# A change to a kernel

A Trainium2 kernel in raw Bass. Each change is traced through the code before it is run; then its result is given, and at the end why.

## The inputs

From the reference program:

~~~python
D_MODEL = 1024
BATCH = 1
SEQ = 1024
DEPTH = 2
GRID_W = 64
Q_BLOCK = 128
HEAD_DIM = 64
EPS = 1e-6
ROPE_THETA = 10000.0
A_HEADS = 8
A_KV_HEADS = 2
A_GROUPS = A_HEADS // A_KV_HEADS
A_Q = A_HEADS * HEAD_DIM
A_KV = A_KV_HEADS * HEAD_DIM
A_OUT = A_Q
B_HEADS = 8
B_NOPE = 64
B_ROPE = 32
B_V = 64
B_Q_LORA = 256
B_KV_LORA = 128
B_OUT = B_HEADS * B_V
C_HEADS = 16
C_KV_HEADS = 4
C_GROUPS = C_HEADS // C_KV_HEADS
C_Q = C_HEADS * HEAD_DIM
C_KV = C_KV_HEADS * HEAD_DIM
WINDOW = 128
EVEN_IN = A_Q + 2 * A_KV + A_OUT + B_Q_LORA + B_KV_LORA + B_ROPE + B_OUT
EVEN_MIX = A_OUT + B_OUT
ODD_IN = C_Q + 2 * C_KV + C_Q
ODD_MIX = C_Q
N_EVEN = (DEPTH + 1) // 2
N_ODD = DEPTH // 2
DEPTH_2 = 1
CHUNK = 64
D_MIX = D_MODEL
D_LRU = D_MIX // 2
LRU_BLOCKS = 8
LRU_BLOCK = D_LRU // LRU_BLOCKS
CONV_WIDTH = 4
LRU_C = 8.0
GLA_HEADS = 4
GLA_DV = (D_MIX - D_LRU) // GLA_HEADS
GLA_DK = GLA_DV // 2
GLA_K = GLA_HEADS * GLA_DK
GLA_V = GLA_HEADS * GLA_DV
GATE_RANK = 16
GATE_TAU = 16.0
def setup_inputs(seed=0):
    out = dict(first_inputs(seed))
    for name, value in second_inputs(seed + 1).items():
        if name != "x":
            out[name + "_2"] = value
    return out
def setup_inputs(seed=0):
    import zlib
    import numpy as np
    out = dict(_drawn_inputs(seed))
    spreads = {}
    factors = {'norm_w': 8.0,
     'a_q_norm': 8.0,
     'a_k_norm': 8.0,
     'b_q_lora_norm': 8.0,
     'b_kv_lora_norm': 8.0,
     'c_sink': 8.0,
     'norm1_2': 2.899,
     'lru_ba_2': 36.326,
     'lru_bi_2': 32.542,
     'gla_b_alpha_2': 8.0,
     'gla_norm_2': 6.818,
     'norm2_2': 4.29,
     'final_norm_2': 7.767,
     'conv_b_2': 3.217}
    for name, (base, spread) in spreads.items():
        noise = np.random.default_rng([zlib.crc32(name.encode()), seed]).standard_normal(out[name].shape)
        drawn = base * np.exp(spread * noise) if base else spread * noise
        out[name] = __import__('jax').numpy.asarray(drawn.astype(out[name].dtype))
    for name, factor in factors.items():
        out[name] = (out[name] * factor).astype(out[name].dtype)
    return out
~~~

## The kernel

This version passes the check below. Parts that the changes do not touch are left out, as marked.

~~~python
from contextlib import ExitStack
import numpy as np
import concourse.bass as bass
from concourse import mybir
F32 = mybir.dt.float32
F32R = mybir.dt.float32r
ALU = mybir.AluOpType
ACT = mybir.ActivationFunctionType
AX_X = mybir.AxisListType.X
P = 128
SEQ = 1024
DM = 1024
# ... lines 13 to 15 left out
HD = 64
# ... lines 17 to 19 left out
A_HEADS, A_KV = 8, 2
B_HEADS, B_NOPE, B_ROPE = 8, 64, 32
# ... lines 22 to 30 left out
E_Q, E_K, E_V, E_GA, E_CQ, E_CKV, E_KR, E_GB = 0, 512, 640, 768, 1280, 1536, 1664, 1696
O_Q, O_K, O_V, O_G = 0, 1024, 1280, 1536
S_LX, S_LG, S_Q, S_K, S_V, S_G, S_Z = 0, 512, 1024, 1280, 1536, 2048, 2560
def shape_constants():
    f = np.float32
# ... lines 36 to 51 stand in the diff
    row, col = tok // GRID_W, tok % GRID_W
    ar, ac = angles(row, HD // 2), angles(col, HD // 2)
    a64 = np.concatenate([ar, ar, ac, ac])
    ang_a = np.concatenate([a64, a64])
    at = angles(tok, B_ROPE)
    ang_b = np.tile(np.concatenate([at, at]), (4, 1))
    rel = np.arange(WIN)[None, :] - P - np.arange(P)[:, None]
    away = np.where(np.abs(rel) <= P, -np.abs(rel), -1e30).astype(f)
# ... lines 60 to 68 stand in the diff
        at += v.shape[1]
    return np.ascontiguousarray(np.concatenate([v.astype(f) for v in parts.values()], 1)), where
class Signal:
    def __init__(self, sem, known):
        self.sem, self.known, self.n, self.values = sem, known, 0, {}
    def up(self, *key, by=1):
        self.n += by
        self.values[key] = self.n
        return self.sem, by
    def landed(self, *key):
        return self.up(*key, by=16)
    def at(self, *key):
        return self.sem, (1 if self.known is None else self.known[key])
# ... lines 82 to 88 left out
    def up(self, *key):
        return self.chain.up(self.name, *key)
    def at(self, *key):
        return self.chain.at(self.name, *key)
def rows(i, n=P):
    return slice(i * n, (i + 1) * n)
def halves(h):
    return slice(h * HALF, (h + 1) * HALF)
def build(nc, d, where, known):
    pe, act, dve, pool, sp = nc.tensor, nc.scalar, nc.vector, nc.gpsimd, nc.sync
    ctx = ExitStack()
    signals = {}
    def signal(name):
        signals[name] = Signal(ctx.enter_context(nc.semaphore(name)), known[name] if known else None)
        return signals[name]
    BASE = 16512
    def place(name, kb, shape, dt=F32):
        return nc.alloc_sbuf_tensor_at(name, shape, dt, offset=BASE + int(kb * 1024))
    def const(name):
        a, n = where[name]
        return d["consts"][:, a:a + n]
    ps = ctx.enter_context(nc.psum_tensor("ps", [P, 8, HALF], F32))
    def pair(b, r=slice(0, P)):
        return ps[r, b:b + 2, :].rearrange("p b n -> p (b n)")
# ... lines 113 to 153 left out
    def cols(w, c0, m=P):
        v = w.rearrange("(k p) n -> p k n", p=P)
        return lambda dst: [(dst, v[:, :, c0:c0 + m])]
# ... lines 157 to 163 left out
    ev_act, ev_dve = signal("ev_act"), signal("ev_dve")
    def evicted(t):
        return (ev_act if tiles[t].gone == "act" else ev_dve).at(t)
    def sp_weights(t):
# ... lines 168 to 170 left out
        for dst, src in tiles[t].pieces(raw):
            sp.dma_start(dst, src).then_inc(*w_loaded[t % 2].landed(t))
# ... lines 173 to 185 left out
    def pe_feature(t, k, high, low):
# ... lines 187 to 192 left out
        for n, (wt, x) in enumerate(((wh, high), (wh, low), (wl, high))):
            for h in range(2):
                last = pe.matmul(ps[0:w.m, 2 * s + h, :], wt[:, k, :], x[:, k, halves(h)],
# ... lines 196 to 214 left out
    def act_evict(t, dst, func=ACT.Copy, scale=1.0):
        act.wait_ge(*w_used.at(t))
        act.activation(dst, pair(2 * (t % 2), slice(0, tiles[t].m)), func, scale=scale).then_inc(*ev_act.up(t))
# ... lines 218 to 220 left out
    EVEN_KR = tile(cols(even_in, E_KR, B_ROPE), m=B_ROPE)
    QK_ORDER = (4, 0, 1, 2, 3)
    EVEN_QK = [tile(cols(even_in, E_Q + i * P)) for i in QK_ORDER]
    EVEN_GATES = [tile(cols(even_in, c0 + i * P)) for i in range(4) for c0 in (E_GA, E_GB)]
    EVEN_PROJ = EVEN_LAT + [EVEN_V, EVEN_KR] + EVEN_QK + EVEN_GATES
    uq = d["b_w_uq"][0].rearrange("(k p) (h e) -> p k h e", p=P, e=B_NOPE + B_ROPE)
# ... lines 227 to 236 left out
    B_PARTS = [("n", 0), ("k", 0), ("r", 0), ("r", 1), ("n", 1), ("k", 1), ("n", 2), ("k", 2), ("n", 3), ("k", 3)]
    uk = d["b_w_uk"][0].rearrange("c h e -> c (h e)")
    B_PROJ = [tile(cols(uk, i * P), kt=1) if part == "k" else tile((nope if part == "n" else ropes)(i), kt=2)
# ... lines 240 to 265 left out
    def act_last_square(n, h, buffer=None, gain=1.0, made=sq_made, summed=sq_summed, at=FIRST):
        buffer, f = buffer or at.sq, DT - 1
        act.wait_ge(*summed.at(n, f - 2))
        act.activation(buffer[:, f % 2, halves(h)], at.x[:, f, halves(h)], ACT.Square, scale=gain).then_inc(*made.up(n, f, h))
    def dve_add_last_square(n, h, buffer=SQX, made=sq_made, summed=sq_summed):
# ... lines 271 to 273 left out
        dve.tensor_tensor(buffer[:, 2, halves(h)], buffer[:, 2, halves(h)], buffer[:, f % 2, halves(h)], ALU.add).then_inc(
# ... lines 275 to 277 left out
    def dve_add_square(n, f, buffer=SQX, made=sq_made, summed=sq_summed):
        dve.wait_ge(*made.at(n, f))
        dve.wait_ge(*summed.at(n, f - 1))
        dve.tensor_tensor(buffer[:, 2, :], buffer[:, 2, :], buffer[:, f % 2, :], ALU.add).then_inc(*summed.up(n, f))
# ... lines 282 to 295 left out
    def dve_inverse_root(n, sums, out):
        dve.tensor_scalar(MS[:, :], sums, 1.0 / DM, EPS, ALU.mult, ALU.add).then_inc(*ms_made.up(n))
        dve.wait_ge(*sr_made.at(n))
        dve.reciprocal(out[:, :], SR[:, :]).then_inc(*rc_made.up(n))
    def dve_spread(n, rc, at=FIRST, spot=None):
# ... lines 301 to 305 left out
    def pe_spread(n, at=FIRST, spot=None, bank=6):
# ... lines 307 to 313 left out
    def dve_normalize(n, gain, shift, turned=None, at=FIRST):
        dve.wait_ge(*spread_turned.at(turned or n))
        for f in range(DT + 1):
# ... lines 317 to 321 left out
            if f:
                p = f - 1
                dve.wait_ge(*n_high.at(n, p))
                dve.scalar_tensor_tensor(at.low[:, p, :], T1[:, p % 2, :], shift[:, p:p + 1] if shift is not None else 0.0,
                                         at.high[:, p, :].bitcast(F32), ALU.add, ALU.subtract).then_inc(*n_low.up(n, p))
    def act_normalize(n, shift, beside={}, at=FIRST):
        for f in range(DT):
# ... lines 329 to 331 left out
            act.activation(at.high[:, f, :], T1[:, f % 2, :], ACT.Identity,
                           bias=shift[:, f:f + 1] if shift is not None else 0.0).then_inc(*n_high.up(n, f))
# ... lines 334 to 341 left out
    def dve_last_residual(t, gate=None, at=FIRST):
        f = DT - 1
        dve.wait_ge(*w_used.at(t))
        for h in range(2):
            dve.scalar_tensor_tensor(at.x[:, f, halves(h)], ps[:, 2 * (t % 2) + h, :], gate[:, f:f + 1] if gate is not None else 1.0,
                                     at.x[:, f, halves(h)], ALU.mult, ALU.add).then_inc(*(ev_dve.up(t) if h else ev_dve.up(t, 0)))
    def dve_residual(t, f, gate=None, at=FIRST):
        dve.wait_ge(*w_used.at(t))
        dve.scalar_tensor_tensor(at.x[:, f, :], pair(2 * (t % 2)), gate[:, f:f + 1] if gate is not None else 1.0, at.x[:, f, :],
                                 ALU.mult, ALU.add).then_inc(*ev_dve.up(t))
# ... lines 352 to 381 left out
        for name, src, n in of:
# ... lines 383 to 399 left out
    mk_used, mk_summed, mod_made = signal("mk_used"), signal("mk_summed"), signal("mod_made")
    MOD_PARTS = [(0, 2), (1, 0), (1, 1), (1, 2)]
    def sp_mod_rows(n):
        (layer, part), k = MOD_PARTS[n // DT], n % DT
        if n >= 2:
            sp.wait_ge(*mk_used.at(n - 2))
        sp.dma_start(MKW[:, n % 2, :], d["ada_w"][layer, rows(k), part * DM:(part + 1) * DM]).then_inc(*mk_loaded[n % 2].landed(n))
    def dve_mod_rows(n):
# ... lines 408 to 410 left out
        if k:
            dve.wait_ge(*mk_used.at(n - 1))
            dve.scalar_tensor_tensor(MKA[:, :], w, c, MKA[:, :], ALU.mult, ALU.add).then_inc(*mk_used.up(n))
# ... lines 414 to 417 left out
    def pe_mod_sums(m):
        pe.wait_ge(*mk_used.at(DT * m + DT - 1))
        if m:
            pe.wait_ge(*mod_made.at("part", m - 1))
# ... lines 422 to 424 left out
    def dve_mod_part(m):
        layer, part = MOD_PARTS[m]
        c = slice(24 * layer + 8 * part, 24 * layer + 8 * part + 8)
        dve.wait_ge(*mk_summed.at(m))
        dve.tensor_tensor(MOD[:, c], ps[:, 6, 0:DT], col["ada_b"][:, c], ALU.add).then_inc(*mod_made.up("part", m))
        if part == 1:
            dve.wait_ge(*mod_made.at("part", m))
            dve_mod_gain(layer)
    def dve_mod_gain(layer):
        dve.scalar_tensor_tensor(GS[:, layer, :], MOD[:, 24 * layer + 8:24 * layer + 16], 1.0,
                                 col["norm_w"][:, 8 * layer:8 * layer + 8], ALU.add, ALU.mult).then_inc(
            *mod_made.up(layer, "gain"))
        dve.wait_ge(*mod_made.at(layer, "gain"))
    def sp_start():
        sp.dma_start(IDENT[:, :], const("ident")).then_inc(*ident_in.landed())
        for i in range(2):
            sp.dma_start(XIN[:, 4 * i:4 * i + 4, :], d["x"][0].rearrange("(t p) n -> p t n", p=P)[:, 4 * i:4 * i + 4, :]).then_inc(
                *x_in[i].landed())
        sp.wait_ge(*packs_clear.at())
        for i, (dst, src) in enumerate(packs):
            sp.dma_start(dst, src).then_inc(*packs_in.landed(i))
        for k in range(DT):
            if k >= 4:
                sp.wait_ge(*awk_used.at(k - 4))
            sp.dma_start(AWK[:, k % 4, :], d["ada_w"][0, rows(k), 0:2 * DM]).then_inc(*awk_loaded[k % 4].landed(k))
# ... lines 450 to 486 left out
    def dve_row_block(k):
# ... lines 488 to 493 left out
        elif k < DT - 1:
            dve.scalar_tensor_tensor(ACK[:, :], w, c, ACK[:, :], ALU.mult, ALU.add).then_inc(*awk_used.up(k))
        else:
            for half in range(2):
                n = slice(half * DM, (half + 1) * DM)
                dve.scalar_tensor_tensor(ACK[:, n], w[:, n], c, ACK[:, n], ALU.mult, ALU.add).then_inc(*awk_used.up(k, half))
# ... lines 500 to 502 left out
    def dve_start():
# ... lines 504 to 513 left out
        dve.tensor_scalar(MS[:, :], S1[:, :], 1.0 / DM, EPS, ALU.mult, ALU.add).then_inc(*ms_made.up(0))
# ... lines 515 to 527 left out
        dve.tensor_tensor(MOD[:, 0:16], ps[:, 4, 0:16], col["ada_b"][:, 0:16], ALU.add).then_inc(*mod_made.up(0, "sum", "first"))
        dve.wait_ge(*mod_made.at(0, "sum", "first"))
        dve_mod_gain(0)
    def dve_modulate():
        for f in range(DT + 1):
            if f < DT and f % 2:
# ... lines 534 to 536 left out
                dve.tensor_scalar(T1[:, f % 2, :], XN[:, f, :], GS[:, 0, f:f + 1], MOD[:, f:f + 1], ALU.mult,
                                  ALU.add).then_inc(*n_scaled.up(0, f))
# ... lines 539 to 545 left out
    def act_modulate():
        act.wait_ge(*mod_made.at(0, "gain"))
# ... lines 548 to 557 left out
            act.activation(HH[:, f, :], T1[:, f % 2, :], ACT.Copy).then_inc(*n_high.up(0, f))
    QKA = place("QKA", 47, [P, 5, SEQ])
    VA = place("VA", 67, [P, TT, P])
    KRS = place("KRS", 71, [P, SEQ], F32R)
# ... lines 562 to 568 stand in the diff
    CKH, CKL = place("CKH", 23, [P, 1, SEQ], F32R), place("CKL", 27, [P, 1, SEQ], F32R)
# ... lines 570 to 575 stand in the diff
    va_turned, va_copied, krs_high, krs_low = signal("va_turned"), signal("va_copied"), signal("krs_high"), signal("krs_low")
    lat_summed, lat_turned = signal("lat_pe").steps("summed", "turned")
    lat_copied, lat_sr, lat_high = signal("lat_act").steps("copied", "sr", "high")
    lat_ms, lat_rc, lat_spread, lat_scaled, lat_low = signal("lat_dve").steps("ms", "rc", "spread", "scaled", "low")
    qk_gains = signal("qk_gains")
    KR = -1
# ... lines 582 to 587 stand in the diff
        sp_weights(EVEN_PROJ[2])
        sp.wait_ge(*x_copied.at(DT - 1))
        sp.dma_start(d["spill"], X[:, :, :]).then_inc(*x_spilled.landed(0))
        for j, t in enumerate(EVEN_PROJ):
            if 0 < j < len(EVEN_PROJ) - 2:
                sp_weights(t + 2)
# ... lines 594 to 604 stand in the diff
        g = (G if G is not None else RG0)[rows_, (r + 1) % 2, :]
        act.wait_ge(*w_used.at(t))
        if not square:
            act.activation(g, pair(2 * (t % 2), rows_), ACT.Copy, scale=gain).then_inc(*ev_act.up(t))
# ... lines 609 to 620 stand in the diff
        return last
    def pe_rope_turn(r):
        pe.wait_ge(*rope_spread.at(r))
        for n in range(TT):
            last = pe.transpose(pair(4)[:, rows(n)], RWD[:, rows(n)], IDENT[:, :])
        last.then_inc(*rope_turned.up(r))
    def dve_rope_norm(r):
        ms, sr, rc = (SMR[:, j, :] for j in range(3))
        dve.tensor_scalar(ms, ps[:, 4, 0:2 * TT], 1.0 / HD, EPS, ALU.mult, ALU.add).then_inc(*rope_ms.up(r))
# ... lines 630 to 632 left out
        dve.tensor_copy(RWD[:, :].rearrange("p (w n) -> p w n", n=HD),
                        rc.unsqueeze(2).to_broadcast([P, 2 * TT, HD])).then_inc(*rope_spread.up(r))
    def act_rope_root(r):
        act.wait_ge(*rope_ms.at(r))
# ... lines 637 to 643 stand in the diff
    def dve_rope_scale(r):
        dve.wait_ge(*rope_turned.at(r))
        dve.wait_ge(*rope_added.at(r))
        q = QKA[:, QK_ORDER[r], :]
        dve.tensor_tensor(q, q, pair(4), ALU.mult).then_inc(*rope_done.up(r))
    def pe_latent_sums(c):
        pe.wait_ge(*ev_act.at(EVEN_LAT[c]))
# ... lines 651 to 658 left out
    def pe_even_proj():
        def beside(j, k):
            r = j - 7
            if k == 1 and 0 <= r < 5:
                if r:
# ... lines 664 to 673 stand in the diff
            if j > 1:
                pe_tile(t, HH, HL, beside=lambda k: beside(j, k))
# ... lines 676 to 700 stand in the diff
        act.activation(LAT[:, c, :], pair(2 * (t % 2)), ACT.Copy).then_inc(*lat_copied.up(c))
        act.activation(SQ2[:, c, :], pair(2 * (t % 2)), ACT.Square).then_inc(*ev_act.up(t))
    def act_latent_roots():
        for n in range(2):
            act.wait_ge(*lat_ms.at(n))
            act.activation(SML[:, n, 1, :], SML[:, n, 0, :], ACT.Sqrt).then_inc(*lat_sr.up(n))
    def act_latent_highs():
        for j, hi in enumerate((CQH[:, 0, :], CQH[:, 1, :], CKH[:, 0, :])):
            act.wait_ge(*lat_scaled.at(j))
            act.activation(hi, LAT[:, j, :], ACT.Copy).then_inc(*lat_high.up(j))
    def act_even_proj():
# ... lines 712 to 714 left out
        for j, t in enumerate(EVEN_PROJ):
# ... lines 716 to 730 left out
            elif j == 17:
                act.wait_ge(*mk_summed.at(3))
                act_a_key(0)
                act_query(A, 0, 0)
                act_query(A, 0, 1)
# ... lines 736 to 741 left out
            elif j == 4:
                act_rope_copy(t, KR, 1.0, slice(0, B_ROPE), square=False)
            elif j < 10:
                r = j - 5
                if r:
                    act.wait_ge(*rope_added.at(r - 2))
                act_rope_copy(t, r, QKG[:, QK_ORDER[r]:QK_ORDER[r] + 1])
            else:
                i = j - 10
                act.wait_ge(*(rope_added.at(3) if i < 2 else rope_done.at(4)))
# ... lines 752 to 755 left out
    def dve_latent_sums():
# ... lines 757 to 759 left out
        dve.tensor_tensor(S1[:, :], ps[:, 4, 0:TT], S1[:, :], ALU.add).then_inc(*lat_ms.up("both"))
        dve.wait_ge(*lat_ms.at("both"))
        dve.tensor_scalar(SML[:, 0, 0, :], S1[:, :], 1.0 / B_QL, EPS, ALU.mult, ALU.add).then_inc(*lat_ms.up(0))
        dve.wait_ge(*lat_summed.at(2))
        dve.tensor_scalar(SML[:, 1, 0, :], ps[:, 6, 0:TT], 1.0 / B_KVL, EPS, ALU.mult, ALU.add).then_inc(*lat_ms.up(1))
# ... lines 765 to 770 left out
    def dve_latents():
        for j, (hi, lo, gain) in enumerate(((CQH[:, 0, :], CQL[:, 0, :], col["q_lora"][:, 0:1]),
# ... lines 773 to 776 left out
            dve.scalar_tensor_tensor(LAT[:, j, :], LAT[:, j, :], gain, pair(4 + 2 * (j // 2)), ALU.mult,
                                     ALU.mult).then_inc(*lat_scaled.up(j))
        for j, (hi, lo) in enumerate(((CQH[:, 0, :], CQL[:, 0, :]), (CQH[:, 1, :], CQL[:, 1, :]), (CKH[:, 0, :], CKL[:, 0, :]))):
            dve.wait_ge(*lat_high.at(j))
            dve.tensor_tensor(lo, LAT[:, j, :], hi.bitcast(F32), ALU.subtract).then_inc(*lat_low.up(j))
    def dve_even_proj():
        dve_modulate()
        dve.tensor_scalar(QKG[:, 0:4], col["a_q_norm"].to_broadcast([P, 4]), HD ** -0.5, None, ALU.mult)
# ... lines 785 to 791 stand in the diff
        for j in range(6, len(EVEN_PROJ)):
            r = j - 7
            if 1 <= r < 6:
                dve_rope_scale(r - 1)
            if 0 <= r < 5:
# ... lines 797 to 802 stand in the diff
                    dve.wait_ge(*krs_high.at(i))
                    dve.tensor_tensor(KRS[64 + 32 * i:96 + 32 * i, :], KRR[0:32, :], KRS[0:32, :].bitcast(F32),
                                      ALU.subtract).then_inc(*krs_low.up(i))
            for n in MOD_ROWS.get(j, ()):
# ... lines 807 to 812 left out
        for piece in range(2):
            rest_query(dve, A, 0, piece)
# ... lines 815 to 817 left out
    t_done, h_out, l_out, pv_done, ot_done, o2_done = (signal("t_done"), signal("h_out"), signal("l_out"),
                                                       signal("pv_done"), signal("ot_done"), signal("o2_done"))
# ... lines 820 to 828 left out
    N = A_HEADS * TT
# ... lines 830 to 833 left out
    A = Dense()
    A.QD1, A.QD2 = two("A_QD1", 3, 192, [P, SEQ]), two("A_QD2", 7, 196, [P, SEQ])
    A.VS = two("A_VS", 75, 200, [P, TT, P])
    A.KS = two("A_KS", 11, 31, [P, SEQ])
    A.OT, A.O2 = place("A_OT", 188, [P, 2, 2 * P]), place("A_O2", 190, [P, 2, 2 * P])
    A.PR = place("A_PR", 143.5, [P, 3, SEQ])
    A.PTH = [place("A_PTH0", 155.5, [P, TT, 2 * P], F32R), place("A_PTH1", 163.5, [P, TT, 2 * P], F32R)]
    A.PTL = [place("A_PTL0", 171.5, [P, TT, 2 * P], F32R), place("A_PTL1", 179.5, [P, TT, 2 * P], F32R)]
    A.RID = place("A_RID", 187.5, [P, 2, HD])
    A.tag = "A"
    A.q = lambda h: QKA[rows(h % 2, HD), h // 2, :]
    A.mix = lambda h: h // 2
    A.passes = lambda h: ((A.QD1[h % 2], A.KS[h // 4]), (A.QD2[h % 2], A.KS[h // 4]))
    A.v_of = lambda h: h // 4
    A.v_first = lambda h: h % 4 == 0
    A.values = lambda h: VA[:, :, rows(h // 4, HD)]
    B = Dense()
    QN, KN, QR = place("QN", 143.5, [P, 4, SEQ]), place("KN", 159.5, [P, 4, SEQ]), place("QR", 175.5, [P, 2, SEQ])
    VB = place("VB", 47, [P, TT, B_HEADS * HD])
    B.QD1, B.QD2 = two("B_QD1", 3, 15, [P, SEQ]), two("B_QD2", 7, 19, [P, SEQ])
    B.VS = two("B_VS", 35, 39, [P, TT, P])
    B.KS, B.QRS = two("B_KS", 11, 23, [P, SEQ]), two("B_QRS", 31, 27, [P, SEQ])
    B.OT, B.O2 = place("B_OT", 43, [P, 2, 2 * P]), place("B_O2", 45, [P, 2, 2 * P])
    B.PR = place("B_PR", 183.5, [P, 3, SEQ])
    B.PTH = [place("B_PTH0", 119.5, [P, TT, 2 * P], F32R), place("B_PTH1", 127.5, [P, TT, 2 * P], F32R)]
    B.PTL = [place("B_PTL0", 135.5, [P, TT, 2 * P], F32R), place("B_PTL1", 195.5, [P, TT, 2 * P], F32R)]
    B.RID = place("B_RID", 203.5, [P, 2, HD])
    B.tag = "B"
    B.q = lambda h: QN[rows(h % 2, HD), h // 2, :]
    B.mix = lambda h: 4 + h // 2
    B.passes = lambda h: ((B.QD1[h % 2], B.KS[h % 2]), (B.QD2[h % 2], B.KS[h % 2]), (B.QRS[h % 2], KRS))
    B.v_of = lambda h: h % 2
    B.v_first = lambda h: True
    B.values = lambda h: VB[:, :, rows(h, HD)]
# ... lines 868 to 870 left out
    def act_query(D, h, piece):
# ... lines 872 to 878 left out
        else:
            src, at = QR[rows(h % 4, 32), h // 4, :], rope_parts_of(h)[piece - 3]
            act.activation(D.QRS[h % 2][at:at + 32, :], src, ACT.Copy).then_inc(*r_high.up(g, h, piece - 3))
    def rest_query(eng, D, h, piece):
# ... lines 883 to 892 left out
        else:
            src, parts = QR[rows(h % 4, 32), h // 4, :], rope_parts_of(h)
            at = parts[piece - 1]
            eng.wait_ge(*r_high.at(g, h, 1))
            eng.tensor_tensor(D.QRS[h % 2][at:at + 32, :], src, D.QRS[h % 2][parts[0]:parts[0] + 32, :].bitcast(F32),
# ... lines 898 to 907 left out
    def pe_dense(D):
        g = D.tag
        for s in range(N + 4):
            if s < N:
# ... lines 912 to 921 left out
                for n, (qs, ks) in enumerate(passes):
                    for j in range(2):
                        last = pe.matmul(ps[:, b + j, :], qs[:, rows(q)], ks[:, halves(j)], start=(n == 0),
                                         stop=(n == len(passes) - 1))
                last.then_inc(*s_done.up(g, s))
            if 2 <= s < N + 2:
# ... lines 928 to 935 left out
            if s >= 4:
                p = s - 3 - s % 2
                pg, h = p // 2, p // 8
                if s % 2 == 0:
# ... lines 940 to 942 left out
                    if pg >= 2:
                        pe.wait_ge(*o2_done.at(g, pg - 2))
# ... lines 945 to 953 left out
    def dve_dense(D):
        g = D.tag
        for s in range(N + 6):
            if s < N:
# ... lines 958 to 960 left out
            if 2 <= s < N + 2:
# ... lines 962 to 964 left out
                for j in range(2):
                    dve.wait_ge(*h_out.at(g, p, j))
                    at = (slice(0, P), slice(4 * j, 4 * j + 4), rows(p % 2))
                    dve.tensor_tensor(D.PTL[p // 2 % 2][at], ps[:, 4 + j, :].rearrange("p (k n) -> p k n", k=4),
                                      D.PTH[p // 2 % 2][at].bitcast(F32), ALU.subtract).then_inc(*l_out.up(g, p, j))
            if 3 <= s < N + 2 and s % 2 == 1:
                pg = (s - 3) // 2
                c = slice(2 * (pg % 2), 2 * (pg % 2) + 2)
# ... lines 973 to 976 left out
            if s >= 7 and s % 2 == 1:
# ... lines 978 to 986 left out
                dve.tensor_tensor(D.O2[o, pg % 2, :], ps[0:HD, 6 + pg % 2, 0:2 * P], D.OT[o, pg % 2, :],
                                  ALU.add).then_inc(*o2_done.up(g, pg))
    def act_dense(D, beside=None):
        g = D.tag
        for s in range(N + 6):
            c = slice(s % 4, s % 4 + 1)
            if 2 <= s < N + 2:
# ... lines 994 to 1000 left out
            if s < N:
# ... lines 1002 to 1006 left out
            if s >= 6 and s % 2 == 0:
                pg = (s - 5) // 2
                act.wait_ge(*pv_done.at(g, pg))
                if pg >= 2:
                    act.wait_ge(*o2_done.at(g, pg - 2))
# ... lines 1012 to 1020 left out
    def pool_dense(D, beside=None):
        g = D.tag
        pool_values(D, 0)
        for s in range(N + 6):
            if 3 <= s < N + 2 and s % 2 == 1:
# ... lines 1026 to 1032 left out
            if s >= 7 and s % 2 == 1:
# ... lines 1034 to 1038 left out
                pool.wait_ge(*o2_done.at(g, pg))
# ... lines 1040 to 1055 left out
    def act_a_key(g):
# ... lines 1057 to 1059 left out
        act.activation(A.KS[g][rows(g, HD), :], QKA[rows(g, HD), 4, :], ACT.Copy).then_inc(*k_high.up("A", g))
    def dve_a_key(g):
        dve.wait_ge(*k_high.at("A", g))
        dve.tensor_tensor(A.KS[g][rows(1 - g, HD), :], QKA[rows(g, HD), 4, :], A.KS[g][rows(g, HD), :].bitcast(F32),
                          ALU.subtract).then_inc(*first_lows[1].up("A", g))
    def act_attention_a():
        def beside(s):
            if s in (16, 18):
                act_high(B_PROJ[(s - 16) // 2])
# ... lines 1069 to 1071 left out
        act_dense(A, beside)
    def dve_attention_a():
        dve_dense(A)
    def pe_attention_a():
        pe.wait_ge(*first_lows[1].at("A", 0))
        pe.wait_ge(*ev_act.at(EVEN_PROJ[-1]))
        pe_dense(A)
    def pool_attention_a():
        pool.wait_ge(*va_copied.at())
        def beside(s):
            if s in (18, 20):
                t = B_PROJ[(s - 18) // 2]
                pool_in_turn()
                pool_low(t)
                pool.wait_ge(*w_low.at(t))
            elif s == 22:
                pool.wait_ge(*uv_high.at())
                pool_in_turn()
# ... lines 1090 to 1096 stand in the diff
        for t in B_PROJ[:2]:
# ... lines 1098 to 1105 stand in the diff
        else:
            pe.wait_ge(*l_out.at("A", N - 1, t))
        for n, (c, w) in enumerate(((CKH, UVH), (CKL, UVH), (CKH, UVL))):
            last = pe.matmul(ps[:, 4 + t % 2, :], c[:, 0, rows(t)], w[:, :], start=(n == 0), stop=(n == 2))
        last.then_inc(*vb_done.up(t))
    def pe_b_proj():
        pe.wait_ge(*e_done.at("A", N - 1))
        pe.wait_ge(*uv_low.at())
# ... lines 1114 to 1126 stand in the diff
    def act_b_proj():
        for i, t in enumerate(B_PROJ):
            part, n = B_PARTS[i]
            if 1 <= i < len(B_PROJ) - 1:
                act_high(t + 1)
            if part == "n":
                act_evict(t, QN[:, n, :], scale=B_SCALE)
            elif part == "r":
                act_rope_copy(t, n, B_SCALE, square=False, G=BG)
# ... lines 1136 to 1146 left out
            if i == 7:
                act.wait_ge(*rope_added.at("B0"))
                act.wait_ge(*mixed.at("A", N // 2 - 1))
                act_query(B, 0, 3)
                act_query(B, 0, 4)
    def pool_b_proj():
        pool_in_turn()
        for t in B_PROJ[2:]:
            pool_low(t)
    def dve_b_proj():
        for piece in range(3):
# ... lines 1158 to 1170 stand in the diff
        def beside(s):
            if s == 16:
                act_high(EVEN_OUT[0])
        act_dense(B, beside)
    def dve_attention_b():
        dve_dense(B)
    def pe_attention_b():
        pe.wait_ge(*vb_copied.at(TT - 1))
        pe.wait_ge(*ev_act.at(B_PROJ[-1]))
        pe_dense(B)
    def pool_attention_b():
        pool.wait_ge(*vb_copied.at(TT - 1))
        pool.wait_ge(*w_used.at(B_PROJ[-1]))
# ... lines 1184 to 1189 left out
    def sp_even_out():
        sp.wait_ge(*rope_added.at("B1"))
        sp_weights(EVEN_OUT[0])
        sp.wait_ge(*mixed.at("B", N // 2 - 1))
        sp_weights(EVEN_OUT[1])
        sp.dma_start(X[:, :, :], d["spill"]).then_inc(*x_back.landed(0))
        for t in EVEN_OUT[2:]:
            sp_weights(t)
    def pe_even_out():
        pe.wait_ge(*e_done.at("B", N - 1))
# ... lines 1200 to 1207 left out
    def act_even_out():
        act.wait_ge(*mixed.at("B", N // 2 - 1))
# ... lines 1210 to 1216 left out
    def dve_even_out():
        dve.wait_ge(*mixed.at("B", N // 2 - 1))
# ... lines 1219 to 1240 left out
    def sp_odd_proj():
# ... lines 1242 to 1244 left out
        sp.dma_start(d["spill"], X[:, :, :]).then_inc(*x_spilled.landed(1))
        for i, t in enumerate(ODD_PROJ[3:]):
            sp_weights(t)
            if i == 0:
                sp.dma_start(AWAY[:, :], const("away")).then_inc(*c_tables.landed(0))
                sp.dma_start(SLOPE[:, :], const("slopes")).then_inc(*c_tables.landed(1))
                sp.dma_start(SINK[:, :], d["c_sink"][0:1, :].to_broadcast([P, C_HEADS])).then_inc(*c_tables.landed(2))
    def pe_odd_proj():
        pe_two_tiles(ODD_PROJ[0], ODD_PROJ[1], HH, HL, lambda k: n_low.at(1, k))
        for i, t in enumerate(ODD_PROJ):
            if i >= 2:
                pe_tile(t, HH, HL)
            if 4 <= i < 6:
                f = i - 4
                pe.wait_ge(*ev_act.at(ODD_KV[2 + f]))
# ... lines 1260 to 1301 left out
    def dve_odd_proj():
# ... lines 1303 to 1305 left out
        dve.tensor_scalar(SP8[:, 2, :], SP8[:, 1, :], 2.0, None, ALU.add).then_inc(*soft.up("two"))
# ... lines 1307 to 1314 left out
        for k in range(terms - 1, -1, -1):
# ... lines 1316 to 1318 left out
            dve.tensor_scalar(SP8[:, 6, :], SP8[:, 6, :], 1.0 / (2 * k + 1), None, ALU.add).then_inc(*soft.up("sum", k))
# ... lines 1320 to 1323 left out
        dve.scalar_tensor_tensor(SP8[:, 7, :], SP8[:, 6, :], 2.0, SP8[:, 7, :], ALU.mult, ALU.add).then_inc(*soft.up("plus"))
# ... lines 1325 to 1419 left out
    def pe_attention_c():
        pe.wait_ge(*vc_copied.at(1))
        pe.wait_ge(*ev_act.at(ODD_PROJ[-2]))
        for u in range(NU + 4):
            if u < NU:
                pe_c_scores(u)
            if u == 1:
                pe.wait_ge(*ev_act.at(ODD_PROJ[-1]))
# ... lines 1428 to 1614 left out
    def sp_odd_out():
# ... lines 1616 to 1619 left out
        sp.dma_start(X[:, :, :], d["spill"]).then_inc(*x_back.landed(1))
# ... lines 1621 to 1652 left out
    def dve_odd_out():
# ... lines 1654 to 1669 left out
        dve.tensor_scalar(RC2[:, :], ps[:, 4, 0:TT], EPS / DM, EPS * EPS, ALU.mult, ALU.add).then_inc(*rc_squared.up())
        dve.wait_ge(*rc_squared.at())
        dve.scalar_tensor_tensor(MS[:, :], ps[:, 5, 0:TT], 1.0 / DM, RC2[:, :], ALU.mult, ALU.add).then_inc(*ms_made.up("gained"))
# ... lines 1673 to 1705 left out
    def sp_second_proj():
        for j, t in enumerate(S_PROJ):
            sp_weights(t)
            if j == 1:
                sp.wait_ge(*bd_clear.at())
                for m, w in enumerate((d["lru_wa_2"], d["lru_wi_2"])):
                    for b in range(2):
                        sp.dma_start(BD[rows(b, HD), :, m, rows(b, HD)],
                                     w[0].rearrange("(t b) i n -> b i t n", b=2)[b]).then_inc(*bd_in.landed(m, b))
                sp.wait_ge(*wal_clear.at())
                sp.dma_start(WAL[P - 16:P, :], d["gla_w_alpha_2"][0]).then_inc(*gla_in.landed(0))
            if j == 4:
                sp.wait_ge(*x_updated.at(DT - 1))
                sp.dma_start(INS[:, :], const("inside")).then_inc(*gla_in.landed(1))
                sp.dma_start(d["spill"], X[:, :, :]).then_inc(*x_spilled.landed(2))
# ... lines 1721 to 1732 left out
    def pe_log_gates():
        pe.wait_ge(*gla_in.at(1))
        pe.wait_ge(*ev_act.at(S_Z16))
# ... lines 1736 to 1745 left out
    def pe_turn_values(f):
        pe.wait_ge(*ev_act.at(S_VAL[f]))
# ... lines 1748 to 1763 left out
    def pe_output(hd):
        f, hr = hd // 2, rows(hd % 2, HD)
        if hd < 2:
            pe.wait_ge(*state.at(NCH - 1, 1))
            pe.wait_ge(*ev_act.at(S_QRY[1]))
# ... lines 1769 to 1916 left out
    def dve_conv(t):
        w = col["conv_w"]
        dve.wait_ge(*ev_act.at(S_LRU[t]))
        if t:
            dve.wait_ge(*lru_ix.at(t - 1))
        dve.tensor_scalar(CV[:, :], LX[:, t % 2, 3:SEQ + 3], w[:, 12 + t:13 + t], col["conv_b"][:, t:t + 1], ALU.mult,
                          ALU.add).then_inc(*lru_conv.up(t, 3))
        for j in range(2, -1, -1):
            dve.wait_ge(*lru_conv.at(t, j + 1))
            dve.scalar_tensor_tensor(CV[:, :], LX[:, t % 2, j:SEQ + j], w[:, 4 * j + t:4 * j + t + 1], CV[:, :], ALU.mult,
                                     ALU.add).then_inc(*lru_conv.up(t, j))
    def dve_recurrent(t):
# ... lines 1929 to 1933 left out
        dve.scalar_tensor_tensor(E2[:, :], E2[:, :], 1.0, RG[:, :], ALU.add, ALU.mult).then_inc(*lru_sq.up(t))
    def dve_scan(t):
# ... lines 1936 to 1938 left out
        dve.tensor_tensor_scan(MIX[:, t, :], AG[:, :], IG[:, :], 0.0, ALU.mult, ALU.add).then_inc(*lru_h.up(t))
    def dve_decay(f):
# ... lines 1941 to 1945 left out
        dve.tensor_tensor_scan(BC[:, :], INS[:, :], LA[f][:, :], 0.0, ALU.mult, ALU.add).then_inc(*gla_bc.up(f))
# ... lines 1947 to 1951 left out
    def dve_keys(f):
        dve.wait_ge(*ev_act.at(S_KEY[f]))
# ... lines 1954 to 1974 left out
    def dve_output_norm(hd):
        small = SM[:, hd % 2, :, :]
        dve.wait_ge(*o_sums.at(hd))
        dve.tensor_scalar(small[:, 0, :], ps[:, 4 + 2 * (hd % 2), 0:TT], 1.0 / P, EPS, ALU.mult, ALU.add).then_inc(*o_ms.up(hd))
# ... lines 1979 to 1986 left out
    def dve_mix(f):
        dve.wait_ge(*ev_act.at(S_GATES[f]))
# ... lines 1989 to 2039 left out
    def sp_second_out():
# ... lines 2041 to 2043 left out
        sp.dma_start(LAST.x[:, 0:2, :], d["spill"][:, 0:2, :]).then_inc(*x_first.landed())
        sp.dma_start(LAST.x[:, 2:DT, :], d["spill"][:, 2:DT, :]).then_inc(*x_back.landed(2))
# ... lines 2046 to 2060 left out
        act_out_tiles(S_OUT, 3, more, at=LAST)
# ... lines 2062 to 2077 left out
        dve_last_residual(t, at=LAST)
# ... lines 2079 to 2083 left out
    NPAIR, NPROD, RING, HK, NPLAIN = D_FF // P, 7, 6, DT // 2, 2
# ... lines 2085 to 2088 left out
    WSR = place("WSR", 95, [P, RING, HK, P])
# ... lines 2090 to 2124 left out
    def sp_pair(j):
# ... lines 2126 to 2133 left out
        for g in range(2):
            sp.dma_start(WS[:, :, g, :], w[:, :, g * D_FF + j * P:g * D_FF + (j + 1) * P]).then_inc(*ws_loaded.landed(j, g))
    def sp_ffn():
        sp_pair(0)
        for j in range(NPAIR):
# ... lines 2139 to 2143 left out
            sp.dma_start(OW[:, :], d["w_ffn_out_2"][0][rows(j), :]).then_inc(*ow_loaded.landed(j))
# ... lines 2145 to 2151 left out
    def act_weight_high(j, o):
        q = at_use(j, o)
        if is_sum(j, o):
            act.wait_ge(*ws_sum.at(q))
            src = WSR[:, q % RING, :, :]
        else:
# ... lines 2158 to 2160 left out
            src = w_block(*plain_block(j, o))
        act.activation(WSH[:, q % RING, :, :], src, ACT.Copy).then_inc(*ws_high.up(q))
    def pool_weight_low(j, o):
        q = at_use(j, o)
        src = WSR[:, q % RING, :, :] if is_sum(j, o) else w_block(*plain_block(j, o))
        pool.wait_ge(*ws_high.at(q))
        pool.tensor_tensor(WSL[:, q % RING, :, :], src, WSH[:, q % RING, :, :].bitcast(F32), ALU.subtract).then_inc(*ws_low.up(q))
# ... lines 2168 to 2300 left out
        for i, dst in enumerate({M3: (CG[:, N2], CU[:, N2]), M5: (CG[:, N1],), M2: (CU[:, N1],)}[o]):
# ... lines 2302 to 2394 left out
    def dve_add(j, name, after, dst, a, b, op=ALU.add, copied=None, waits=()):
# ... lines 2396 to 2608 left out
def kernel(**inputs):
    import concourse.bacc as bacc
    from concourse.bass_utils import run_bass_kernel_spmd
    consts, where = shape_constants()
# ... lines 2613 to 2624 left out
~~~

## The check

Each version is built for the chip and then run in the instruction-level simulator with its race detector on. The run must end, and the outputs must be finite and agree with the reference within bounds. A version can fail by a data race, a semaphore race, a deadlock, NaN or inf, wrong values, a read of memory that it has not written, or a refusal by the build. The simulator fills memory that was never written with NaN and refuses most reads of bytes that still belong to an earlier tile. The race detector takes semaphore waits and drains, with what follows from them, as order. Queue order serves between TensorE's matmuls and transposes, except in the row-tile case below; on another engine it does not order a compute instruction's write after an earlier compute instruction's read, whatever the distance. It also counts as data races, when nothing orders them, two engines on one PSUM bank and 32-partition quadrant, reads included; two matmuls from different row tiles of one tiling mode into one bank and quadrant; and two Pool instructions in which different Q7 cores both read or both write the same 16 partitions, the cores being counted from each operand's start partition. A wait on an engine's compute instruction covers its earlier compute instructions. Most reads of SBUF or PSUM bytes last written under another tensor's name are refused, padding included.

## Change 1, to the kernel above

~~~diff
--- before.py
+++ after.py
@@ -36,16 +36,8 @@
     tok = np.arange(SEQ)
     ident = np.eye(P, dtype=f)
     blk64 = np.kron(np.eye(2), np.ones((HD, HD))).astype(f)
-    def swap(width):
-        h = width // 2
-        m = np.zeros((P, P), f)
-        for p in range(P):
-            q = p % width
-            if q < h:
-                m[p + h, p] = -1.0
-            else:
-                m[p - h, p] = 1.0
-        return m
+    def turned_sign(width):
+        return np.where(np.arange(P) % width < width // 2, -1.0, 1.0)[:, None]
     def angles(pos, dim):
         inv = (f(THETA) ** (-np.arange(0, dim, 2, dtype=f) / f(dim))).astype(f)
         return (pos.astype(f)[None, :] * inv[:, None]).astype(f)
@@ -60,9 +52,8 @@
     slopes = (2.0 ** (-8.0 * np.arange(1, C_HEADS + 1, dtype=f) / C_HEADS)).astype(f)
     slopes = np.tile(slopes[None, :], (P, 1))
     inside = np.tile((tok % CHUNK != 0).astype(f)[None, :], (P, 1))
-    parts = dict(ident=ident, blk64=blk64, swapA=swap(HD // 2), swapB=swap(B_ROPE),
-                 slopes=slopes, away=away, cosA=np.cos(ang_a), sinA=np.sin(ang_a),
-                 cosB=np.cos(ang_b), sinB=np.sin(ang_b), inside=inside)
+    parts = dict(ident=ident, blk64=blk64, slopes=slopes, away=away, cosA=np.cos(ang_a), sinA=np.sin(ang_a) * turned_sign(HD // 2),
+                 cosB=np.cos(ang_b), sinB=np.sin(ang_b) * turned_sign(B_ROPE), inside=inside)
     at, where = 0, {}
     for k, v in parts.items():
         where[k] = (at, v.shape[1])
@@ -562,7 +553,7 @@
     VFA = place("VFA", 75, [P, SEQ])
     RG0, COSA, RSQ = place("RG0", 79.5, [P, 2, SEQ]), place("COSA", 87.5, [P, SEQ]), place("RSQ", 91.5, [P, 2, SEQ])
     SINA, RT2, RWD = place("SINA", 99.5, [P, SEQ]), place("RT2", 103.5, [P, SEQ]), place("RWD", 107.5, [P, SEQ])
-    SWAPA, BLK, SWAPB = place("SWAPA", 43, [P, P]), place("BLK", 43.5, [P, P]), place("SWAPB", 79, [P, P])
+    BLK = place("BLK", 43.5, [P, P])
     COSB, SINB = place("COSB", 111.5, [P, SEQ]), place("SINB", 115.5, [P, SEQ])
     LAT, SQ2, WDL = place("LAT", 3, [P, 3, SEQ]), place("SQ2", 15, [P, 3, SEQ]), place("WDL", 27, [P, 2, SEQ])
     CQH, CQL = place("CQH", 35, [P, 2, SEQ], F32R), place("CQL", 15, [P, 2, SEQ], F32R)
@@ -570,6 +561,7 @@
     KRR = place("KRR", 31, [P, SEQ])
     tables_in = signal("tables_in")
     rope_mm, rope_turned = signal("rope_pe").steps("mm", "turned")
+    rope_swapped = signal("rope_swapped")
     rope_copied, rope_sr = signal("rope_act").steps("copied", "sr")
     rope_ms, rope_rc, rope_spread, rope_parts, rope_added, rope_done = signal("rope_dve").steps(
         "ms", "rc", "spread", "parts", "added", "done")
@@ -582,6 +574,11 @@
     MOD_ROWS = {6: range(0, 3), 7: range(3, 6), 8: range(6, 8), 9: range(8, 10), 10: range(10, 13), 11: range(13, 16),
                 12: range(16, 20), 13: range(20, 24), 14: range(24, 28), 15: range(28, 32)}
     MOD_SUMS = {(9, 6): 0, (12, 1): 1, (14, 1): 2, (16, 1): 3}
+    def sp_swap(r, src, dst, parts, width=16):
+        for b in range(parts // width):
+            sp.dma_start(dst[rows(b, width), :], src[rows(b ^ 1, width), :]).then_inc(*rope_swapped.landed(r, b))
+    def swap_landed(r, parts, width=16):
+        return rope_swapped.at(r, parts // width - 1)
     def sp_even_proj():
         sp_weights(EVEN_PROJ[0])
         sp_weights(EVEN_PROJ[1])
@@ -594,11 +591,17 @@
             if j == 0:
                 sp.wait_ge(*ack_summed.at(1))
                 sp.wait_ge(*n_low.at(0, DT - 1))
-                for i, (dst, n) in enumerate(((COSA, "cosA"), (SINA, "sinA"), (SWAPA, "swapA"), (BLK, "blk64"), (COSB, "cosB"),
-                                              (SINB, "sinB"), (SWAPB, "swapB"))):
+                for i, (dst, n) in enumerate(((COSA, "cosA"), (SINA, "sinA"), (BLK, "blk64"), (COSB, "cosB"), (SINB, "sinB"))):
                     sp.dma_start(dst[:, :], const(n)).then_inc(*tables_in.landed(i))
             if j == 5:
+                sp.wait_ge(*ev_act.at(EVEN_KR))
+                sp_swap(KR, RG0[:, (KR + 1) % 2, :], RT2, B_ROPE)
                 sp.wait_ge(*lat_low.at(2))
+            elif 6 <= j < 11:
+                r = j - 6
+                sp.wait_ge(*rope_copied.at(r))
+                sp.wait_ge(*rope_added.at(r - 1))
+                sp_swap(r, RG0[:, (r + 1) % 2, :], RT2, P)
             for n in MOD_ROWS.get(j, ()):
                 sp_mod_rows(n)
     def act_rope_copy(t, r, gain, rows_=slice(0, P), square=True, G=None):
@@ -609,12 +612,6 @@
             return
         act.activation(g, pair(2 * (t % 2), rows_), ACT.Copy, scale=gain).then_inc(*rope_copied.up(r))
         act.activation(RSQ[rows_, r % 2, :], pair(2 * (t % 2), rows_), ACT.Square).then_inc(*ev_act.up(t))
-    def pe_rope_swap(t, r, swap, rows_=slice(0, P), G=None):
-        g = (G if G is not None else RG0)[rows_, (r + 1) % 2, :]
-        pe.wait_ge(*ev_act.at(t))
-        for h in range(2):
-            last = pe.matmul(ps[rows_, 6 + h, :], swap[rows_, rows_], g[:, halves(h)], start=True, stop=True)
-        return last
     def pe_rope_norm(r):
         for n in range(TT):
             last = pe.matmul(ps[:, 4, 2 * n:2 * n + 2], RSQ[:, r % 2, rows(n)], BLK[:, 0:P:HD], start=True, stop=True)
@@ -637,7 +634,7 @@
         act.activation(SMR[:, 1, :], SMR[:, 0, :], ACT.Sqrt).then_inc(*rope_sr.up(r))
     def dve_rope_add(r, dst, cos, sin, rows_=slice(0, P)):
         g, t2 = RG0[rows_, (r + 1) % 2, :], RT2[rows_, :]
-        dve.tensor_tensor(t2, pair(6, rows_), sin[rows_, :], ALU.mult).then_inc(*rope_parts.up(r, 0))
+        dve.tensor_tensor(t2, t2, sin[rows_, :], ALU.mult).then_inc(*rope_parts.up(r, 0))
         dve.tensor_tensor(g, g, cos[rows_, :], ALU.mult).then_inc(*rope_parts.up(r, 1))
         dve.wait_ge(*rope_parts.at(r, 1))
         dve.tensor_tensor(dst, t2, g, ALU.add).then_inc(*rope_added.up(r))
@@ -664,10 +661,12 @@
                     pe.wait_ge(*rope_done.at(r - 1))
                 else:
                     pe.wait_ge(*va_copied.at())
+                pe.wait_ge(*ev_act.at(EVEN_QK[r]))
                 pe_rope_norm(r).then_inc(*rope_mm.up(r))
             elif (j, k) in MOD_SUMS:
                 m = MOD_SUMS[j, k]
-                pe.wait_ge(*rope_parts.at(2 if m == 0 else 4, 0))
+                if m == 0:
+                    pe.wait_ge(*lat_scaled.at(2))
                 pe_mod_sums(m)
         pe_two_tiles(EVEN_PROJ[0], EVEN_PROJ[1], HH, HL, lambda k: n_low.at(0, k))
         for j, t in enumerate(EVEN_PROJ):
@@ -676,25 +675,17 @@
             if 1 <= j < 4:
                 pe_latent_sums(j - 1)
             elif j == 4:
-                pe.wait_ge(*tables_in.at(6))
+                pe.wait_ge(*tables_in.at(4))
                 pe_latent_turn(0)
                 pe_latent_turn(1)
             elif j == 5:
-                pe.wait_ge(*lat_scaled.at(2))
-                pe_rope_swap(EVEN_KR, KR, SWAPB, slice(0, B_ROPE)).then_inc(*rope_mm.up(KR))
+                pe.wait_ge(*lat_scaled.at(1))
                 pe.wait_ge(*ev_act.at(EVEN_V))
                 for n in range(TT):
                     last = pe.transpose(pair(4)[:, rows(n)], VFA[:, rows(n)], IDENT[:, :])
                 last.then_inc(*va_turned.up())
-            elif 6 <= j < 12:
-                if j >= 7:
-                    pe_rope_turn(j - 7)
-                if j < 11:
-                    r = j - 6
-                    pe.wait_ge(*rope_parts.at(r - 1, 0))
-                    if r == 3:
-                        pe.wait_ge(*mod_made.at("part", 0))
-                    pe_rope_swap(EVEN_QK[r], r, SWAPA)
+            elif 7 <= j < 12:
+                pe_rope_turn(j - 7)
     def act_latent(c):
         t = EVEN_LAT[c]
         act.wait_ge(*w_used.at(t))
@@ -785,7 +776,8 @@
         dve.tensor_copy(QKG[:, 4:5], col["a_k_norm"]).then_inc(*qk_gains.up())
         dve_latent_sums()
         dve_latents()
-        dve.wait_ge(*rope_mm.at(KR))
+        dve.wait_ge(*tables_in.at(4))
+        dve.wait_ge(*swap_landed(KR, B_ROPE))
         dve_rope_add(KR, KRR[0:B_ROPE, :], COSB, SINB, slice(0, B_ROPE))
         dve.wait_ge(*va_turned.at())
         dve.tensor_copy(VA[:, :, :].rearrange("p t n -> p (t n)"), pair(4)).then_inc(*va_copied.up())
@@ -797,6 +789,7 @@
                 dve.wait_ge(*rope_mm.at(r))
                 dve_rope_norm(r)
                 dve.wait_ge(*rope_added.at(r - 1))
+                dve.wait_ge(*swap_landed(r, P))
                 dve_rope_add(r, QKA[:, QK_ORDER[r], :], COSA, SINA)
             if j == 13:
                 for i in range(2):
@@ -1090,7 +1083,7 @@
                 pool.tensor_tensor(UVL[:, :], UV[:, :], UVH[:, :].bitcast(F32), ALU.subtract).then_inc(*uv_low.up())
                 pool.wait_ge(*uv_low.at())
         pool_dense(A, beside)
-    BG, BT2 = place("BG", 63, [P, 2, SEQ]), place("BT2", 196, [P, SEQ])
+    BG, BT2 = place("BG", 63, [P, 2, SEQ]), place("BT2", 192, [P, 2, SEQ])
     B_SCALE = (B_NOPE + B_ROPE) ** -0.5
     VB_AFTER = 4
     def sp_b_proj():
@@ -1098,8 +1091,12 @@
             sp_weights(t)
         sp.wait_ge(*w_used.at(EVEN_PROJ[-1]))
         sp.dma_start(UV[:, :], d["b_w_uv"][0].rearrange("c h e -> c (h e)")).then_inc(*uv_in.landed())
-        for t in B_PROJ[2:]:
+        for i, t in enumerate(B_PROJ[2:], 2):
             sp_weights(t)
+            if 5 <= i < 7:
+                r = i - 5
+                sp.wait_ge(*ev_act.at(B_PROJ[2 + r]))
+                sp_swap(f"B{r}", BG[:, (r + 1) % 2, :], BT2[:, r, :], P)
     def pe_b_values(t):
         if t >= 2:
             pe.wait_ge(*vb_copied.at(t - 2))
@@ -1114,13 +1111,6 @@
         for i, t in enumerate(B_PROJ):
             high, low = (CKH, CKL) if B_PARTS[i][0] == "k" else (CQH, CQL)
             pe_tile(t, high, low)
-            if 3 <= i < 5:
-                r = i - 3
-                if r == 0:
-                    pe.wait_ge(*o2_done.at("A", N // 2 - 1))
-                else:
-                    pe.wait_ge(*rope_parts.at("B0", 0))
-                pe_rope_swap(B_PROJ[2 + r], r, SWAPB, G=BG).then_inc(*rope_mm.up(f"B{r}"))
             if VB_AFTER <= i < VB_AFTER + 4:
                 pe_b_values(2 * (i - VB_AFTER))
                 pe_b_values(2 * (i - VB_AFTER) + 1)
@@ -1158,13 +1148,11 @@
             rest_query(dve, B, 0, piece)
         for r in range(2):
             g, dst = BG[:, (r + 1) % 2, :], QR[:, r, :]
-            dve.wait_ge(*rope_mm.at(f"B{r}"))
-            if r:
-                dve.wait_ge(*rope_added.at("B0"))
-            dve.tensor_tensor(BT2[:, :], pair(6), SINB[:, :], ALU.mult).then_inc(*rope_parts.up(f"B{r}", 0))
+            dve.wait_ge(*swap_landed(f"B{r}", P))
+            dve.tensor_tensor(BT2[:, r, :], BT2[:, r, :], SINB[:, :], ALU.mult).then_inc(*rope_parts.up(f"B{r}", 0))
             dve.tensor_tensor(g, g, COSB[:, :], ALU.mult).then_inc(*rope_parts.up(f"B{r}", 1))
             dve.wait_ge(*rope_parts.at(f"B{r}", 1))
-            dve.tensor_tensor(dst, BT2[:, :], g, ALU.add).then_inc(*rope_added.up(f"B{r}"))
+            dve.tensor_tensor(dst, BT2[:, r, :], g, ALU.add).then_inc(*rope_added.up(f"B{r}"))
         for piece in (3, 4):
             rest_query(dve, B, 0, piece)
     def act_attention_b():
~~~

### Trace

1. Hunks in order.
 - Constants: `swap` matrices go; `turned_sign` multiplies `sinA` and `sinB`.
 - SBUF: `SWAPA` and `SWAPB` go; `BLK` stays at 43.5 KB.
 - New single semaphore `rope_swapped`; `sp_swap` issues parts/16 DMAs of 16 partitions, each +16; `swap_landed` names the last.
 - `sp_even_proj`: five tables; swaps for KR at j=5 and r=0..4 at j=6..10, RG0 to RT2.
 - `pe_rope_swap` goes, with its writes to banks 6 and 7. `dve_rope_add` multiplies RT2 in place.
 - `beside`: a wait on `ev_act` for RSQ; the mod-sum wait becomes `lat_scaled.at(2)` for m=0.
 - `pe_even_proj`: `tables_in.at(4)`, `lat_scaled.at(1)`, only the turns stay. DVE gains waits on tables and swaps.
 - Part B: `BT2` becomes [P, 2, SEQ] at 192 KB; `sp_b_proj` swaps B0 at i=5 and B1 at i=6; the PE swaps and their waits go; `dve_b_proj` waits on `swap_landed`.

2. Values. The old matrix has `m[p + h, p] = -1.0` for q < h, so out[p] = -g[p+16] there and +g[p-16] otherwise, with width 32 for both A and B. The copy takes 16-row block b from block b^1, and the sign sits in sin by destination partition. Block 0 reads block 1 with -1, block 1 reads block 0 with +1. The rotation is unchanged.

3. Does the KR swap read and write safely? `sp.wait_ge(*ev_act.at(EVEN_KR))` follows the ACT write of RG0[0:32, 0]. Two DMAs fill RT2[0:32]; DVE waits for key (KR, 1), and 32//16-1 = 1. Its sin and cos reads follow `tables_in.at(4)`. The RT2 bytes lie between SINA and RWD; SP has already passed `ack_summed.at(1)` and `n_low.at(0, DT - 1)`, the waits that let it fill SINA beside them. Every byte read in partitions 0..31 is written under RT2.

4. A trips. r=0: SP waits `rope_copied.at(0)` and `rope_added.at(-1)`, which is KR's, then moves 8 blocks into RT2. DVE waits (0, 7) before overwriting g with cos*g, so the DMA's reads are finished. r=2 reuses slot 1: ACT waits `rope_added.at(0)`, which lies behind DVE's wait on swap 0. r=4: SP waits `rope_added.at(3)`. Each new group of increments starts only after DVE has passed its wait for the previous group, because `rope_added(r-1)` comes after `swap_landed(r-1)` on DVE. The count is unambiguous for KR and all five A swaps.

5. Can SP's blocking close a cycle? At SP j=7 it waits for `rope_added(0)`: DVE at j=7 needs `rope_mm(0)`, from PE tile 7 at k=1, whose weights were issued at SP j=5, and swap 0 from SP j=6. DVE's j=6 mod rows come from SP j=6, after swap 0, which needs only KR's addition. At SP j=10 it waits `rope_added(3)`: DVE j=10, PE tile 10, weights issued at SP j=8, and swap 3 from j=9. PE's sum at (9, 6) needs rows to n=7, which SP issues at j=8 after `rope_added(1)`, obtainable from tile 8. No cycle appears.

6. Banks. At j=5 PE transposes V into banks 4 and 5. `dve_latents` reads `pair(4 + 2 * (j // 2))`, so latents 0 and 1 use banks 4-5 and `lat_scaled.at(1)` suffices; latent 2 reads 6-7. The first new writer of bank 6 is mod sum 0, behind `lat_scaled.at(2)`; later sums wait on `mod_made` of the part before. RSQ's read now has its own `ev_act.at(EVEN_QK[r])`.

7. The B hunk drops `pe.wait_ge(*o2_done.at("A", N // 2 - 1))`. Does attention B's first write of banks 6 and 7 race DVE's last A reads? ACT at i=7 waits `rope_added.at("B0")`, issued by DVE after `dve_dense(A)`, and PE enters B after `ev_act.at(B_PROJ[-1])`. That chain orders the banks.

8. BT2 now spans 192..200 KB, over A.QD1[1] (192..196) and A.QD2[1] (196..200). SP writes after `ev_act.at(B_PROJ[2])`; that eviction follows PE's tile, which follows all A scores. B.PR reaches 195.5, so its slot 2 overlaps BT2 slot 0; ACT has by then waited for `rope_added("B0")`. A.O2 ends at 192. These overlaps are ordered on the printed lines.

9. Is the semaphore count unambiguous in B as well? The loop gives i=5: `sp_weights`, wait `ev_act.at(B_PROJ[2])`, eight DMAs keyed B0. Then i=6: `sp_weights(B_PROJ[6])`, wait `ev_act.at(B_PROJ[3])`, eight DMAs keyed B1. Earlier swaps total KR 2×16 = 32 plus 5×128 = 640, so 672. DVE's B0 wait is for 800; B1 brings the count to 928. There is no `rope_added.at("B0")` wait and no wait on B0's landing in SP's queue before B1 is issued.

10. Could another wait order them? `ev_act.at(B_PROJ[3])` depends on ACT at i=3, and ACT meets `rope_added("B0")` only at i=7. PE tile B_PROJ[3] no longer has a swap wait. The body of `sp_weights` has left-out lines; its visible use concerns raw weight buffers two tiles apart, B_PROJ[4] for this call, whose high half ACT makes at i=3 and low half Pool makes. Neither printed stage waits for B0's swap or for DVE's rope.

11. So both groups may be in flight on `rope_swapped`. The Trainium skill's DMA page says a DMA's +16 is up to sixteen separate +1 posts from engines that finish independently, completion is not FIFO per issuing engine, and two in-flight DMAs sharing one semaphore can satisfy an earlier wait early. With 16 partitions each copy uses 16 engines: some may already post B1 increments while a slow one still owes B0's, and the count reaches 800. DVE would then read an incomplete BT2[:, 0, :] and overwrite BG slot 1 under a live DMA read. The two BT2 slots separate the data, not the counts. The printed weight and row streams alternate semaphores, `w_loaded[t % 2]` and `mk_loaded[n % 2]`, for just this overlap.

12. The eight DMAs inside one group share the semaphore too, but only the total is awaited, so that alone is harmless. The B1 wait at 928 needs everything and is sound.

13. Ranking: the A part appears ordered, and sizes and engines are legal. The first fault forecast is DVE's wait for B0 at 800, which B1's increments can also meet: a semaphore race. The data race on BT2 or BG follows from the same gap. The residual doubt is an unseen wait inside `sp_weights`.

Verdict before the run: it fails with a semaphore race (chance of passing: 14 in 100).

### Result

The version failed with a semaphore race.

~~~text
SemaphoreRace: DVE (I-19200) waits for semaphore $148 rope_swapped >= 800, which can be met by SP (I-469) (incremented it to 688), SP (I-470) (incremented it to 704), SP (I-471) (incremented it to 720), SP (I-472) (incremented it to 736), SP (I-473) (incremented it to 752), SP (I-474) (incremented it to 768), SP (I-475) (incremented it to 784), SP (I-476) (incremented it to 800) and also by SP (I-471) (incremented it to 720), SP (I-472) (incremented it to 736), SP (I-473) (incremented it to 752), SP (I-474) (incremented it to 768), SP (I-475) (incremented it to 784), SP (I-476) (incremented it to 800), SP (I-481) (incremented it to 816), SP (I-482) (incremented it to 832): on hardware the wait may pass after either.
~~~

## Trying a fix

Steps 9 to 11 found it: I-469 to I-476 are B0's eight copies (688 to 800). I-481 and I-482 (816, 832), B1's first two, can replace I-469 and I-470. SP needs to wait for B0's total before issuing B1.

~~~diff
--- before.py
+++ after.py
@@ -1097,4 +1097,6 @@
                 r = i - 5
                 sp.wait_ge(*ev_act.at(B_PROJ[2 + r]))
+                if r:
+                    sp.wait_ge(*swap_landed("B0", P))
                 sp_swap(f"B{r}", BG[:, (r + 1) % 2, :], BT2[:, r, :], P)
     def pe_b_values(t):
~~~

SP's wait for 800 precedes every B1 increment, so neither that wait nor DVE's can be met by B1. The counts stay at 800 and 928. SP waits only for copies it has already issued, so no new cycle through DVE or ACT arises. No space changes. The remaining risk is a fault hidden behind the first, such as BT2's wider span meeting B.PTL[1] or A's query tiles; the printed waits appear to order both. Chance of passing: 87 in 100.

The patched version passed the check.

The pass confirms that B1's copies, held behind B0's total, leave no race on the semaphore or the data; the patched version was not run on a chip. It cures the fault and gives up the overlap of B1's copies with B0's. No other place needs mending: KR's group is the first, each A swap already waits for `rope_added.at(r - 1)`, and B0's wait for `ev_act.at(B_PROJ[2])` lies behind ACT's wait for `rope_done.at(4)`, if ACT runs part A before part B, an order that is not printed. The try's "SP needs to wait" is too strict: a second semaphore for B1's group would also keep the counts apart. The forecast's "the printed waits appear to order both" rests partly on left-out waits for `B.PTL[1]`.

## Why change 1 failed

The deciding rule comes from the Trainium skill's DMA page: each +16 is a set of separate engine posts, completion is not FIFO, and two DMAs in flight on one semaphore can satisfy an early wait. An uncounted increment is safe once it is ordered after the counted ones, which SP's new wait supplies. Before the change, PE made the swaps, and `pe.wait_ge(*rope_parts.at("B0", 0))` held B1's behind DVE's read of B0's.

On a chip DVE could read unlanded rows of `BT2[:, 0, :]` and overwrite BG under a DMA still reading it; that harm follows from the page and was not run.

The trace in hindsight. The trace's forecast was right. Steps 9 to 11 decided it.

One clause of step 10 is false: "PE tile B_PROJ[3] no longer has a swap wait". The removed waits stood after `pe_tile(t, high, low)` at i=3 and i=4, so that tile never had one before it. In step 5, "which needs only KR's addition" is false as well: swap 0 also waits for `rope_copied.at(0)`, as step 4 says.

Step 3's order for the first RT2 write was inferred from SINA beside it, step 7 relied on a call order that is not printed, and step 10 left the body of `sp_weights` open. The message settles the last: no unseen wait orders B1 behind B0's landing. The BT2 and BG race of steps 11 and 13 has the same cause, and the patched version does not have it.

To carry over. When groups of DMAs share one counting semaphore and the total of an earlier group is awaited by itself, check for each later group that its issuer has waited for the group before to land, or for something that follows the consumer's wait on it. Separate destination slots do not separate the counts.
